# A change to a kernel

A Trainium2 kernel in Tile for eight cores. Each change is traced through the code before it is run; then its result is given, and at the end why.

## The inputs

From the reference program:

~~~python
D_MODEL = 2048
BATCH = 1
SEQ = 256
DEPTH = 1
RMS_EPS = 1e-6
ATTN_HEADS = 16
ATTN_HEAD_DIM = 128
Q_LORA = 512
KV_LORA = 256
IDX_HEADS = 16
IDX_DIM = 64
INDEX_TOPK = 256
Q_BLOCK = 128
SSM_EXPAND = 2
SSM_INNER = SSM_EXPAND * D_MODEL
SSM_HEAD_DIM = 64
SSM_HEADS = SSM_INNER // SSM_HEAD_DIM
SSM_GROUPS = 8
SSM_HEADS_PER_GROUP = SSM_HEADS // SSM_GROUPS
SSM_STATE = 128
SSM_CONV = 4
SSM_CONV_DIM = SSM_INNER + 2 * SSM_GROUPS * SSM_STATE
SSM_CHUNK = 256
PEER_HEADS = 8
PEER_NKEYS = 128
PEER_EXPERTS = PEER_NKEYS * PEER_NKEYS
PEER_KEY_DIM = 128
PEER_TOPK = 16
PEER_BLOCK = 128
IN_WIDTHS = (Q_LORA, KV_LORA, IDX_DIM, IDX_HEADS, SSM_INNER, SSM_CONV_DIM, SSM_HEADS, D_MODEL, D_MODEL)
IN_WIDTH = sum(IN_WIDTHS)
IN_OFFSETS = tuple(int(o) for o in np.cumsum(IN_WIDTHS)[:-1])
kernel_name = "hybrid_dsa_mamba2_peer_block"
~~~

The reference program's inputs, by name, type and shape, before any split over the cores:

~~~text
x: bfloat16 [1, 256, 2048]
g_norm1: bfloat16 [1, 2048]
w_in: bfloat16 [1, 2048, 15248]
g_cq: bfloat16 [1, 512]
g_ckv: bfloat16 [1, 256]
w_uq: bfloat16 [1, 512, 2048]
w_ukv: bfloat16 [1, 256, 4096]
g_qn: bfloat16 [1, 128]
g_kn: bfloat16 [1, 128]
w_iq: bfloat16 [1, 512, 1024]
w_o_attn: bfloat16 [1, 2048, 2048]
conv_w: bfloat16 [1, 4, 6144]
conv_b: bfloat16 [1, 6144]
dt_bias: bfloat16 [1, 64]
a_log: bfloat16 [1, 64]
d_skip: bfloat16 [1, 64]
g_ssm: bfloat16 [1, 4096]
w_o_ssm: bfloat16 [1, 4096, 2048]
w_out: bfloat16 [1, 2048, 2048]
g_norm2: bfloat16 [1, 2048]
w_peer_q: bfloat16 [1, 2048, 2048]
peer_keys: bfloat16 [1, 8, 2, 128, 128]
peer_u: bfloat16 [1, 16384, 2048]
peer_v: bfloat16 [1, 16384, 2048]
~~~

## The kernel

This version passes the check below. Parts that the changes do not touch are left out, as marked.

~~~python
import ml_dtypes
import numpy as np
from concourse import bass, mybir
BF = mybir.dt.bfloat16
F32 = mybir.dt.float32
U32 = mybir.dt.uint32
ALU = mybir.AluOpType
ACT = mybir.ActivationFunctionType
AX = mybir.AxisListType
G8 = [list(range(8))]
EIGHT = ("core_a", "core_b", "hbm")
EPS = 1e-6
NEG = -1.0e30
SENT = -3.0e38
KB = 1024
# ... lines 16 to 29 left out
        for tt in range(2):
# ... lines 31 to 51 left out
def kernel(tc, ins, outs):
    nc = tc.nc
    V, S, P, T, SY = nc.vector, nc.scalar, nc.gpsimd, nc.tensor, nc.sync
# ... lines 55 to 59 left out
    with tc.manual_schedule(engines={mybir.EngineType.PE, mybir.EngineType.DVE, mybir.EngineType.Activation, mybir.EngineType.Pool}), tc.sbuf_pool(name="small", bufs=1) as sm, tc.sbuf_pool(name="arena", bufs=1) as ar, \
            tc.psum_pool(name="pa", bufs=3) as ppa, tc.psum_pool(name="pf", bufs=5) as ppf:
        def at(shape, dtype, off, name, bufs=1):
            return ar.tile(shape, dtype, name=name, offset=off, bufs=bufs)
        def pa(shape, dtype=F32):
            return ppa.tile(shape, dtype, name="pa", tag="pa")
        def pf(shape, dtype=F32):
            return ppf.tile(shape, dtype, name="pf", tag="pf")
# ... lines 68 to 74 left out
        class Region:
            def __init__(self, lo, hi):
                self.cur, self.hi = lo, hi
            def __call__(self, shape, dtype, name, bufs=1):
# ... lines 79 to 81 left out
                assert self.cur <= self.hi, (name, self.cur, self.hi)
# ... lines 83 to 86 left out
        def ld(out, in_, depth=3, behind=None):
            i = SY.dma_start(out=out, in_=in_).ins
            if behind is not None:
# ... lines 90 to 94 left out
            chain.append(i)
            return i
        RA = Region(0, 64 * KB)
        RM = Region(152 * KB, 184 * KB)
# ... lines 99 to 105 left out
        call = [RA([128, 848], F32, f"call{tt}") for tt in range(2)]
        constb = sm.tile([128, constb_np.shape[1]], BF, name="constb")
        S.dma_start(out=constb[:, 0:256], in_=constb_d[:, 0:256])
# ... lines 109 to 115 left out
        for tt in range(2):
# ... lines 117 to 119 left out
        S.dma_start(out=vecs[0:16, :], in_=ins["g_norm1"][0, :].rearrange("(k p) -> k p", p=128))
# ... lines 121 to 126 left out
        S.activation(warm[:], onesb[:], ACT.Exp)
        mhalf = sm.tile([128, 8], F32, name="mhalf")
        V.memset(mhalf[:], -0.5)
# ... lines 130 to 142 left out
        P.dma_start(out=vecs[36:40, :], in_=cw[0, :, bass.ds(pid * 128 + 4096, 128)])
        P.dma_start(out=vecs[40:41, :], in_=cb[0:1, bass.ds(pid * 128 + 4096, 128)])
        P.dma_start(out=vecs[41:45, :], in_=cw[0, :, bass.ds(pid * 128 + 5120, 128)])
        P.dma_start(out=vecs[45:46, :], in_=cb[0:1, bass.ds(pid * 128 + 5120, 128)])
# ... lines 147 to 149 left out
        P.dma_start(out=vecs[32:36, :], in_=cb[0, bass.ds(pid * 512, 512)].rearrange("(c p) -> c p", p=128))
        g2b = sm.tile([128, 2], BF, name="g2b")
        P.dma_start(out=vecs[46:50, :], in_=ins["g_cq"][0, :].rearrange("(c p) -> c p", p=128))
        P.dma_start(out=vecs[50:52, :], in_=ins["g_ckv"][0, :].rearrange("(c p) -> c p", p=128))
        e1_block = tc.collective(replica_groups=G8, shared_outs=[call[tt][:].rearrange("p (r c) -> p r c", r=8) for tt in range(2)], sems=1)
# ... lines 155 to 160 left out
        cdiag0 = RM.cur
        cdiag = RM([128, 6, 4, 128], BF, "cdiag")
        dch = RM([128, 256], BF, "dch")
        V.memset(dch[:], 0.0)
        cins = [RM([128, 259], BF, f"cin{i}") for i in range(6)]
        for i in range(6):
            V.memset(cins[i][:, 0:3], 0.0)
        bct = RM([128, 2, 256], BF, "bct")
        xsT = RM([128, 4, 256], BF, "xsT")
# ... lines 170 to 187 left out
        hT = at([128, 16, 256], BF, 144 * KB, "hT")
# ... lines 189 to 192 left out
        xb = [[pf([128, 8, 128], BF) for _ in range(2)] for _ in range(2)]
        for tt in range(2):
            for k in range(16):
                T.transpose(xb[tt][k // 8][:, k % 8, :], xt[tt][:, k * 128:(k + 1) * 128], identb)
            if tt == 0:
# ... lines 198 to 202 left out
                V.tensor_copy(g1b[:], gps[:].unsqueeze(2).to_broadcast([128, 16, 2]))
                V.tensor_copy(g1T[:], gps[:])
                S.activation(junk[:], xt[0][:], ACT.Square, accum_out=ssq[:, 0:1])
        def gmul(k):
            pair = lambda t: t[:, k].rearrange("p k (c u) -> p k c u", u=2)
            V.tensor_tensor(pair(wgh), pair(wc), g1b[:, k].unsqueeze(2).to_broadcast([128, 8, 53, 2]), ALU.mult)
            for h in range(2):
                kh = slice(k.start + 4 * h, k.start + 4 * h + 4)
                P.tensor_tensor(wgf[:, kh], wc[:, kh], g1T[:, kh].unsqueeze(2).to_broadcast([128, 4, 106]), ALU.mult)
        def hts(lo, hi):
            for k in range(lo, hi):
                V.tensor_scalar(hT[:, k, :], xT[:, k, :], g1T[:, k:k + 1], None, ALU.mult)
# ... lines 215 to 220 left out
        S.activation(junk2[:], xt[1][:], ACT.Square, accum_out=ssq[:, 1:2])
        V.tensor_tensor(wgl[:, 8:12], wgf[:, 8:12], wgh[:, 8:12], ALU.subtract)
        ms = sm.tile([128, 2], F32, name="ms")
        V.tensor_scalar(ms[:], ssq[:], 1.0 / 2048, EPS, ALU.mult, ALU.add)
        V.tensor_tensor(wgl[:, 12:16], wgf[:, 12:16], wgh[:, 12:16], ALU.subtract)
        lat = [pa([128, 106]) for _ in range(2)]
        vps = pf([128, 52], BF)
# ... lines 228 to 231 left out
        rst = sm.tile([128, 2], F32, name="rst")
        P.tensor_tensor(rst[:], ms[:], mhalf[:, 0:2], ALU.pow)
# ... lines 234 to 236 left out
        def cdiags(*ii, eng=None):
            for i in ii:
                for j in range(4):
                    if eng is None:
                        S.activation(cdiag[:, i, j, :], identb, ACT.Copy, scale=vT[:, ccol(i, j):ccol(i, j) + 1])
# ... lines 242 to 244 left out
        def htsa(lo, hi):
            for k in range(lo, hi):
                S.activation(hT[:, k, :], xT[:, k, :], ACT.Copy, scale=g1T[:, k:k + 1])
        htsa(11, 13)
        def bcast_diag(col2, eng=None):
            diag = sm.tile([128, 2, 128], F32, name="diag")
            for tt in range(2):
                if eng is None:
                    V.tensor_scalar(diag[:, tt, :], ident, col2[:, tt:tt + 1], None, ALU.mult)
                else:
                    eng.activation(diag[:, tt, :], ident, ACT.Copy, scale=col2[:, tt:tt + 1])
# ... lines 256 to 261 left out
        for tt in range(2):
            gate_e1 = V.tensor_scalar(cm[tt][:], lat[tt][:], rst[:, tt:tt + 1], None, ALU.mult)
        call8 = [call[tt][:].rearrange("p (r c) -> p r c", r=8) for tt in range(2)]
        e1.wait_inc(e1.sems[0], sum(e1.remote_dma_broadcast_einops(call8[tt], cm[tt][:], remote_sem=e1.sems[0], repeat="R p f -> S p R f") for tt in range(2)), acquire=call8)
        e1_block.__exit__(None, None, None)
        dg = bcast_diag(rst, S)
# ... lines 268 to 286 left out
        for nm, n in (("g_qn", 128), ("g_kn", 128), ("g_ssm", 512), ("d_skip", 8)):
            rv[nm] = rowv[:, o:o + n]
            rows.append((rv[nm], ins[nm][0:1, :].to_broadcast([128, n])))
            o += n
        xown = RM([128, 2, 256], BF, "xown")
        rows.append((xown[:], x_d[0, :, bass.ds(pid * 256, 256)].rearrange("(t p) c -> p t c", p=128)))
        wz = [at([128, 8, 512], BF, (88 + 8 * i) * KB, f"wz{i}") for i in range(2)]
        big = [(wuq[:], ins["w_uq"][0].rearrange("(k p) c -> p k c", p=128)), (wukv[:], ins["w_ukv"][0].rearrange("(k p) c -> p k c", p=128))]
        for i in range(4):
            big.append((wz[i // 2][:, 4 * (i % 2):4 * (i % 2) + 4, :], w_in[0, 512 * i:512 * i + 512, bass.ds(pid * 512 + 848, 512)].rearrange("(k p) c -> p k c", p=128)))
# ... lines 297 to 309 left out
            for g in range(4):
                ld(un[j][32 * g:32 * g + 32], ins["peer_u"][0, j * 128:(j + 1) * 128, 512 * g:512 * g + 512].rearrange("(m k) d -> k m d", k=32),
                   depth=8, behind=behind)
        def utrans(*jj):
            for j in jj:
                uT[j] = at([128, 8, 128, 2], BF, int((nat[j - 1] if j else 28) * KB), f"uT{j}")
                src = un[j][:].rearrange("p m d -> p (m d)").bitcast(U32).rearrange("p (m h b i) -> p m b h i", m=4, h=2, b=8)
                dst = uT[j][:].rearrange("p b e z -> p (b e z)").bitcast(U32).rearrange("p (b m k) -> p m b k", b=8, m=4)
                for m in range(4):
                    V.transpose(dst[:, m], src[:, m])
        uload(0)
        uload(1)
        woa = at([128, 16, 256], BF, 80 * KB, "woa")
        for q in range(2):
            ld(woa[:, 8 * q:8 * q + 8, :], ins["w_o_attn"][0, 1024 * q:1024 * q + 1024, :].rearrange("(k p) c -> p k c", p=128), depth=8 if q == 0 else 5)
        def proj(i, lo=0, hi=16, b=None):
            if b is None:
                b = pf([128, 256])
            for k in range(lo, hi):
                lw = wbc[i - 4][:, k, :] if i >= 4 else wxs[i // 2][:, k, (i % 2) * 128:(i % 2 + 1) * 128]
                T.matmul(b[:], lhsT=lw, rhs=hT[:, k, :], start=(k == 0), stop=(k == 15))
            return b
        def cin(i, b):
            V.tensor_tensor(cins[i][:, 3:259], b[:], rstb[:], ALU.mult)
        def conv(i):
            c = pf([128, 256])
            for j in range(4):
                T.matmul(c[:], lhsT=cdiag[:, i, j, :], rhs=cins[i][:, j:j + 256], start=(j == 0), stop=(j == 3))
            return c
        def silu(i, c):
            cc = ccol(i, 4)
            S.activation(bct[:, i - 4, :] if i >= 4 else xsT[:, i, :], c[:], ACT.Silu, bias=vT[:, cc:cc + 1])
        def table(func):
            S.activation(warm[:], onesb[:], func)
        def cqscale(cc, hi=True, lo=True):
            d, g, b = (cqT, gqc, cqp[cc // 2][:, cc % 2, :]) if cc < 4 else (ckT, gkc, ckp[:, cc - 4, :])
            c = cc % 4
            if hi:
                S.activation(d[0][:, c, :], b, ACT.Copy, scale=g[:, c:c + 1])
            if lo:
                V.scalar_tensor_tensor(d[1][:, c, :], b, g[:, c:c + 1], d[0][:, c, :], ALU.mult, ALU.subtract)
        def ctrans(c0):
            b = (pf if c0 < 512 else pa)([128, 2, 256])
            for c in range(2):
                for tt in range(2):
                    T.transpose(b[:, c, tt * 128:(tt + 1) * 128], call[tt][:, c0 + c * 128:c0 + (c + 1) * 128], ident)
            return b
        p0 = proj(0)
        rbp = bcast_mm(dg)
        rstb = sm.tile([128, 256], F32, name="rstb")
        V.tensor_copy(rstb[:], rbp[:])
        cin(0, p0)
        dtp = pf([128, 2, 8])
        dtk = sm.tile([128, 2, 8], F32, name="dtk")
        for tt in range(2):
            for k in range(16):
                T.matmul(dtp[:, tt, :], lhsT=hT[:, k, tt * 128:(tt + 1) * 128], rhs=wdt[:, k, :], start=(k == 0), stop=(k == 15))
        for tt in range(2):
            V.tensor_scalar(dtk[:, tt, :], dtp[:, tt, :], rst[:, tt:tt + 1], None, ALU.mult)
        p1 = proj(1, 0, 8)
        cdiags(0, eng=V)
        def convp(i):
            t = [at([128, 256], F32, (130 + j) * KB, f"cp{i}_{j}") for j in range(4)]
            for j in range(4):
                S.activation(t[j][:], cins[i][:, j:j + 256], ACT.Copy, scale=vT[:, ccol(i, j):ccol(i, j) + 1])
            P.tensor_tensor(t[0][:], t[0][:], t[1][:], ALU.add)
            P.tensor_tensor(t[2][:], t[2][:], t[3][:], ALU.add)
            P.tensor_tensor(t[0][:], t[0][:], t[2][:], ALU.add)
            return t[0]
        ssc = sm.tile([128, 2, 2], F32, name="ssc")
        cj = RA([128, 512], BF, "cj")
        rsc = sm.tile([128, 2], F32, name="rsc")
        epsr = sm.tile([128, 2, 4], F32, name="epsr")
        WG = Region(WG0, WG0 + 18 * KB)
        cqT = [WG([128, 4, 256], BF, f"cqT{i}") for i in range(2)]
        ckT = [WG([128, 2, 256], BF, f"ckT{i}") for i in range(2)]
        kxT = [WG([128, 256], BF, f"kxT{i}") for i in range(2)]
        kx2 = [WG([128, 2, 64], F32, f"kx2_{tt}") for tt in range(2)]
        csf = WG([128, 4, 32], F32, "csf")
        csT = [RA([128, 4, 32], BF, f"csT{i}") for i in range(2)]
# ... lines 390 to 395 stand in the diff
                            cqp[q][:].rearrange("p c (t n) -> p c t n", t=2)[:, :, :, bass.ds(pid * 16, 16)],
                            gqc[:, 2 * q:2 * q + 2].unsqueeze(2).unsqueeze(3).to_broadcast([128, 2, 2, 16]), ALU.mult)
        V.tensor_copy(csT[0][:], csf[:])
        V.tensor_tensor(csT[1][:], csf[:], csT[0][:], ALU.subtract)
        kxp = pa([128, 256])
        for tt in range(2):
            T.transpose(kxp[:, tt * 128:(tt + 1) * 128], kx2[tt][:].rearrange("p a c -> p (a c)"), ident)
        dtt = pf([8, 256])
        for tt in range(2):
            T.transpose(dtt[:, tt * 128:(tt + 1) * 128], dtk[:, tt, :], ident)
        wb = pa([128, 16])
        for tt in range(2):
            T.matmul(wb[:], lhsT=selx[:, tt, :], rhs=call[tt][:, 832:848], start=(tt == 0), stop=(tt == 1))
        proj(1, 8, 16, p1)
        hvf = sm.tile([8, 4], F32, name="hvf")
        V.tensor_copy(dcm[:, 1, :], dtt[:])
        S.copy(kxT[0][:], kxp[:])
        V.tensor_tensor(kxT[1][:], kxp[:], kxT[0][:], ALU.subtract)
        for cc in range(4):
            cqscale(cc)
        P.tensor_copy(hvf[:, 0:2], hv[:])
        wm = sm.tile([128, 2, 2, 4], F32, name="wm")
        w4 = sm.tile([128, 4], F32, name="w4")
# ... lines 419 to 424 stand in the diff
            for i in range(2):
                for k in range(4):
                    T.matmul(qb[:, h, :], lhsT=wiq[:, k, h * 128:(h + 1) * 128], rhs=csT[i][:, k, :], start=(n == 0), stop=(n == 7))
                    n += 1
        qiT = [RA([128, 8, 32], BF, f"qiT{i}") for i in range(2)]
        S.copy(qiT[0][:], qb[:])
        V.tensor_tensor(qiT[1][:], qb[:], qiT[0][:], ALU.subtract)
        p2 = proj(2, 0, 8)
        S.activation(hvf[:, 2:3], hvf[:, 1:2], ACT.Exp)
        S.activation(dcm[:, 2, :], dcm[:, 1, :], ACT.Abs, bias=hvf[:, 0:1])
        S.activation(dcm[:, 2, :], dcm[:, 2, :], ACT.Exp, scale=-1.0)
        P.tensor_scalar(dcm[:, 3, :], dcm[:, 1, :], hvf[:, 0:1], 0.0, ALU.add, ALU.max)
        nat[6], nat[7] = wuqo, RA.cur / KB
        rls = [RA([128, 256], F32, f"rl{i}") for i in range(2)] + [at([128, 256], F32, (128 + i) * KB, f"rl{2 + i}") for i in range(2)]
        def ilogits(i):
            z, g = i // 2, i % 2
            b = pa([128, 256])
            for n, (a, kk) in enumerate(((0, 0), (1, 0), (0, 1))):
                T.matmul(b[:], lhsT=qiT[a][64 * z:64 * z + 64, 4 * g:4 * g + 4, :].rearrange("p h q -> p (h q)"), rhs=kxT[kk][64 * z:64 * z + 64, :], start=(n == 0), stop=(n == 2))
            V.tensor_scalar(rls[i][:], b[:], 0.0, w4[:, i:i + 1], ALU.max, ALU.mult)
        ilogits(0)
        ilogits(1)
        cdiags(1, eng=V)
        cin(1, p1)
        proj(2, 8, 16, p2)
        ilogits(2)
        ilogits(3)
        c0 = conv(0)
        c1 = conv(1)
        V.tensor_tensor(rls[0][:], rls[0][:], rls[1][:], ALU.add)
        V.tensor_tensor(rls[2][:], rls[2][:], rls[3][:], ALU.add)
        V.tensor_tensor(rls[0][:], rls[0][:], rls[2][:], ALU.add)
        S.activation(dcm[:, 2, :], dcm[:, 2, :], ACT.Ln, bias=1.0)
        table(ACT.Silu)
        silu(0, c0)
        silu(1, c1)
        cin(2, p2)
        p3 = proj(3, 0, 8)
        scp = pa([32, 256])
        T.matmul(scp[:], lhsT=fold, rhs=rls[0][:], start=True, stop=True)
        work = RA([32, 256], F32, "work")
        m8 = sm.tile([32, 8], F32, name="m8")
        V.scalar_tensor_tensor(work[:], nonc, NEG, scp[:], ALU.mult, ALU.add)
        proj(3, 8, 16, p3)
        P.tensor_tensor(dcm[:, 0, :], dcm[:, 2, :], dcm[:, 3, :], ALU.add)
        P.tensor_scalar(dcm[:, 2, :], dcm[:, 0, :], hvf[:, 2:3], -1.0, ALU.mult, ALU.mult)
        def topk():
            for _ in range(8):
                V.max(m8[:], work[:])
                yield
                V.match_replace(work[:], m8[:], work[:], SENT)
                yield
        tk = topk()
        def step(n=1):
            for _ in range(n):
                next(tk, None)
        a2 = convp(2)
        silu(2, a2)
        step(3)
        V.tensor_tensor_scan(dcm[:, 1, :], dcm[:, 4, :], dcm[:, 2, :], 0.0, ALU.mult, ALU.add)
        V.tensor_copy(dch[0:8, :], dcm[:, 1, :])
        P.tensor_tensor(dcm[:, 2, :], dcm[:, 1, :], dch[0:8, :], ALU.subtract)
        dcl = RA([8, 256], BF, "dcl")
        P.tensor_copy(dcl[:], dcm[:, 2, :])
        P.tensor_tensor(dch[64:72, :], dcm[:, 2, :], dcl[:], ALU.subtract)
        S.copy(dch[32:40, :], dcl[:])
        step(1)
        cin(3, p3)
        step(2)
        ckp = ctrans(512)
        p4 = proj(4)
        cin(4, p4)
        step(1)
        cqscale(4)
        step(1)
        cqscale(5)
        step(1)
        dps = pf([128, 2, 2, 8])
        for tt in range(2):
            for w in range(2):
                T.transpose(dps[:, tt, w, :], dcm[:, w, tt * 128:(tt + 1) * 128], ident[0:8, 0:8])
# ... lines 506 to 520 stand in the diff
        m01 = RA([32, 256], BF, "m01")
# ... lines 522 to 547 stand in the diff
        cbs = RM([128, 3, 128], BF, "cbs")
        S.copy(cbs[:], cbp[:])
        ex = sm.tile([128, 2, 8], F32, name="ex")
        V.tensor_tensor(ex[:, 0, :], c0b[:], dct[:, 0, 1, :], ALU.subtract)
        V.tensor_tensor(ex[:, 1, :], dct[:, 1, 1, :], c0b[:], ALU.subtract)
        S.activation(ex[:], ex[:], ACT.Exp)
        gq = sm.tile([128, 128], F32, name="gq")
        V.tensor_scalar(gq[:], rv["g_qn"], 128.0 ** -0.5, None, ALU.mult)
        V.tensor_tensor(ex[:, 0, :], ex[:, 0, :], dct[:, 0, 0, :], ALU.mult)
        ss8 = sm.tile([128, 2, 4], F32, name="ss8")
        qkn0 = RA.cur
        qkn = [RA([128, 4, 128], F32, f"qkn{tt}") for tt in range(2)]
        vv = RA([128, 2, 2, 128], BF, "vv")
        rs8 = sm.tile([128, 2, 4], F32, name="rs8")
        def qkv(tt):
            qp = pa([128, 2, 128])
            n = 0
            for i in range(2):
                for k in range(4):
                    T.matmul(qp[:].rearrange("p j d -> p (j d)"), lhsT=cqT[i][:, k, tt * 128:(tt + 1) * 128], rhs=wuq[:, k, :], start=(n == 0), stop=(n == 7))
                    n += 1
            kp = pf([128, 2, 2, 128])
            n = 0
            for i in range(2):
                for k in range(2):
                    kv = slice(0, 2 - i)
                    T.matmul(kp[:, :, kv, :], lhsT=ckT[i][:, k, tt * 128:(tt + 1) * 128], rhs=wukv[:, k, :].rearrange("p (j a d) -> p j a d", j=2, a=2)[:, :, kv, :], start=(n == 0), stop=(n == 3))
                    n += 1
            return qp, kp
        def qkss(tt, qp, kp):
            for j in range(2):
                S.activation(cj[:, 0:128], qp[:, j, :], ACT.Square, accum_out=ss8[:, tt, j:j + 1], scale=128.0 ** -0.5)
            for j in range(2):
                S.activation(cj[:, 0:128], kp[:, j, 0, :], ACT.Square, accum_out=ss8[:, tt, 2 + j:3 + j], scale=128.0 ** -0.5)
            S.activation(vv[:, tt], kp[:, :, 1, :], ACT.Copy, scale=rsc[:, tt:tt + 1])
            V.tensor_tensor(rs8[:, tt, :], ss8[:, tt, :], epsr[:, tt, :], ALU.add)
            P.tensor_tensor(rs8[:, tt, :], rs8[:, tt, :], mhalf[:, 0:4], ALU.pow)
        def qknorm(tt, qp, kp):
            for j in range(2):
                V.scalar_tensor_tensor(qkn[tt][:, j, :], qp[:, j, :], rs8[:, tt, j:j + 1], gq[:], ALU.mult, ALU.mult)
            for j in range(2):
                V.scalar_tensor_tensor(qkn[tt][:, 2 + j, :], kp[:, j, 0, :], rs8[:, tt, 2 + j:3 + j], rv["g_kn"], ALU.mult, ALU.mult)
        qk0 = qkv(0)
        wd = [RM([128, 8, 128], BF, f"wd{tt}") for tt in range(2)]
        V.tensor_tensor(wd[0][:], dec[:, 0], cbs[:, 0:1, :].to_broadcast([128, 8, 128]), ALU.mult)
        qk1 = qkv(1)
        V.tensor_tensor(wd[1][:], dec[:, 1], cbs[:, 1:2, :].to_broadcast([128, 8, 128]), ALU.mult)
        qkss(0, *qk0)
        qknorm(0, *qk0)
# ... lines 597 to 611 stand in the diff
                b = pf([128, 256])
            for k in range(lo, hi):
                T.matmul(b[:], lhsT=wg[i // 2][:, k, (i % 2) * 128:(i % 2 + 1) * 128], rhs=hT[:, k, :], start=(k == 0), stop=(k == 15))
            return b
        def gtanh(i, b):
            V.tensor_tensor(thg[:, i, :], b[:], rstb[:], ALU.mult)
            S.activation(thg[:, i, :], thg[:, i, :], ACT.Tanh, scale=0.5)
        qkT = [RA([128, 4, 256], BF, f"qkT{i}") for i in range(2)]
        assert RA.cur <= 60 * KB, RA.cur / KB
        def qkt(w):
            b = pa([128, 2, 256])
            for j in range(2):
                for tt in range(2):
                    T.transpose(b[:, j, tt * 128:(tt + 1) * 128], qkn[tt][:, 2 * w + j, :], ident)
            S.copy(qkT[0][:, 2 * w:2 * w + 2, :], b[:])
            V.tensor_tensor(qkT[1][:, 2 * w:2 * w + 2, :], b[:], qkT[0][:, 2 * w:2 * w + 2, :], ALU.subtract)
        ssy = sm.tile([128, 2], F32, name="ssy")
        RZ = Region(128 * KB, 136 * KB)
        y2 = [RZ([128, 512], F32, f"y2_{tt}") for tt in range(2)]
        yj = RZ([128, 512], F32, "yj")
        msy = sm.tile([128, 2], F32, name="msy")
        rsy = sm.tile([128, 2], F32, name="rsy")
        RY = Region(cdiag0, cdiag0 + 6 * KB)
        ysT = [RY([128, 4, 128], BF, f"ysT{tt}") for tt in range(2)]
        yns = [RY([128, 512], BF, f"yn{tt}") for tt in range(2)]
        def yout(tt):
            yp = pf([128, 512])
            for h in range(8):
                T.matmul(yp[:, h * 64:(h + 1) * 64], lhsT=wd[tt][:, h, :], rhs=xdt[tt][:, h, :], start=(h == 0), stop=False)
            T.matmul(yp[:], lhsT=identb, rhs=xd[tt][:].rearrange("p h e -> p (h e)"), start=False, stop=True)
            return yp
        def ysq(tt):
            S.activation(yj[:], y2[tt][:], ACT.Square, accum_out=ssy[:, tt:tt + 1])
        def ypow(tt):
            V.tensor_scalar(msy[:, tt:tt + 1], ssy[:, tt:tt + 1], 1.0 / 512, EPS, ALU.mult, ALU.add)
            P.tensor_tensor(rsy[:, tt:tt + 1], msy[:, tt:tt + 1], mhalf[:, 0:1], ALU.pow)
        def ynorm(tt):
            V.scalar_tensor_tensor(yns[tt][:], y2[tt][:], rsy[:, tt:tt + 1], rv["g_ssm"], ALU.mult, ALU.mult)
        def ytrans(tt):
            b = pf([128, 4, 128], BF)
            for c in range(4):
                T.transpose(b[:, c, :], yns[tt][:, c * 128:(c + 1) * 128], identb)
            return S.copy(ysT[tt][:], b[:])
        atT = sm.tile([128, 2, 256], BF, name="atT")
        lg = [at([128, 2, 256], F32, qkn0 + tt * 2 * KB, f"lg{tt}") for tt in range(2)]
        pb = [at([128, 2, 256], BF, WG0 + (10 + tt) * KB, f"pb{tt}") for tt in range(2)]
        mx = [sm.tile([128, 3, 2], F32, name=f"mx{tt}") for tt in range(2)]
        def attout(tt):
            pT = at([128, 2, 2, 128], BF, WG0 + (8 + tt) * KB, f"pT{tt}")
            tb = pa([128, 2, 2, 128], BF)
            for j in range(2):
                for st in range(tt + 1):
                    T.transpose(tb[:, j, st, :], pb[tt][:, j, st * 128:(st + 1) * 128], identb)
            S.copy(pT[:, :, 0:tt + 1, :], tb[:, :, 0:tt + 1, :])
            return pT
        def attout2(tt, pT):
            ob = pa([128, 2, 128])
            for j in range(2):
# ... lines 670 to 676 stand in the diff
        xdt = [at([128, 8, 64], BF, (140 + st) * KB, f"xdt{st}") for st in range(3)]
        xd = [RM([128, 8, 64], BF, f"xd{st}") for st in range(2)]
        for st in range(2):
            xp = pf([128, 512], BF)
            for c in range(4):
                T.transpose(xp[:, c * 128:(c + 1) * 128], xsT[:, c, st * 128:(st + 1) * 128], identb)
            S.copy(xtok[st][:].rearrange("p h e -> p (h e)"), xp[:])
        qknorm(1, *qk1)
        for st in range(2):
            V.tensor_tensor(xdt[st][:], xtok[st][:], dct[:, st, 0, :].unsqueeze(2).to_broadcast([128, 8, 64]), ALU.mult)
            P.tensor_tensor(xd[st][:], xtok[st][:], rv["d_skip"].unsqueeze(2).to_broadcast([128, 8, 64]), ALU.mult)
        V.tensor_tensor(xdt[2][:], xtok[0][:], ex[:, 0, :].unsqueeze(2).to_broadcast([128, 8, 64]), ALU.mult)
        keys = sm.tile([128, 2, 128], BF, name="keys")
        ld(keys[:], ins["peer_keys"][0, 0].rearrange("c k d -> k c d"))
        for j in range(2, 5):
            uload(j)
        aall = at([128, 8, 512], BF, WG0, "aall")
        sall = at([128, 8, 2, 4, 128], BF, 12 * KB, "sall")
        with tc.collective(replica_groups=G8, shared_outs=[aall[:], sall[:, :, 0], sall[:, :, 1]], sems=3, stream="m") as cc:
            def e3a():
                n = cc.remote_dma_broadcast_einops(aall[:], atT[:].rearrange("p j t -> p (j t)"), remote_sem=cc.sems[2], repeat="R p f -> S p R f")
                cc.wait_inc(cc.sems[2], n, acquire=[aall[:]])
            def e3(tt):
# ... lines 700 to 713 stand in the diff
                b = pa([128, 2, 256])
                for j in range(2):
                    for n, (a, kk) in enumerate(((0, 0), (1, 0), (0, 1))):
                        T.matmul(b[:, j, 0:sl], lhsT=qkT[a][:, j, tt * 128:(tt + 1) * 128], rhs=qkT[kk][:, 2 + j, 0:sl], start=(n == 0), stop=(n == 2))
                lgb.append(b)
            for tt in range(2):
                sl = 128 * (tt + 1)
                V.scalar_tensor_tensor(lg[tt][:, :, 0:sl], mall[:, tt:tt + 1, 0:sl].to_broadcast([128, 2, sl]), NEG, lgb[tt][:, :, 0:sl], ALU.mult, ALU.add)
                V.tensor_reduce(mx[tt][:, 0, :], lg[tt][:, :, 0:sl], AX.X, ALU.max, negate=True)
                for j in range(2):
                    S.activation(lg[tt][:, j, 0:sl], lg[tt][:, j, 0:sl], ACT.Exp, bias=mx[tt][:, 0, j:j + 1], accum_out=mx[tt][:, 1, j:j + 1])
            def probs(tt):
                sl = 128 * (tt + 1)
                V.reciprocal(mx[tt][:, 2, :], mx[tt][:, 1, :])
                for j in range(2):
                    V.tensor_scalar(pb[tt][:, j, 0:sl], lg[tt][:, j, 0:sl], mx[tt][:, 2, j:j + 1], None, ALU.mult)
            yp0 = yout(0)
            yp1 = yout(1)
# ... lines 732 to 738 stand in the diff
            yo = at([128, 8, 64], F32, dcmo, "yo")
            yof = yo[:].rearrange("p h e -> p (h e)")
            V.tensor_tensor(yo[:], op[:], ex[:, 1, :].unsqueeze(2).to_broadcast([128, 8, 64]), ALU.mult)
            pT0, pT1 = attout(0), attout(1)
# ... lines 743 to 749 stand in the diff
            gate(1, 8, 16, g1)
            e3a()
            ysq(1)
            ypow(1)
            gtanh(0, g0)
            ytrans(0)
            e3(0)
            ynorm(1)
            gtanh(1, g1)
            g2_ = gate(2)
            gate_e3 = ytrans(1)
            e3(1)
        gtanh(2, g2_)
        utrans(1)
        g3 = gate(3)
        gtanh(3, g3)
        utrans(2)
        xTown = sm.tile([128, 2, 2, 128], BF, name="xTown")
        xps = pf([128, 2, 2, 128], BF)
        for tt in range(2):
            xz = xown[:, tt, :].rearrange("p (c z) -> p z c", z=2)
            for z in range(2):
                T.transpose(xps[:, tt, z, :], xz[:, z, :], identb)
        S.copy(xTown[:], xps[:])
        wout = at([128, 16, 256], BF, 176 * KB, "wout")
        for q in range(2):
            ld(wout[:, 8 * q:8 * q + 8, :], ins["w_out"][0, 1024 * q:1024 * q + 1024, :].rearrange("(k p) c -> p k c", p=128), depth=8, behind=gate_e3 if q == 0 else None)
        wpq = at([128, 16, 256], BF, 168 * KB, "wpq")
        wpqv = ins["w_peer_q"][0].rearrange("(r b i z) c -> r i b (z c)", r=8, b=8, i=16)
        uload(5)
        def ldwpq(r, behind=None):
            ld(wpq[16 * r:16 * r + 16].rearrange("p (b z) c -> p b (z c)", z=2), wpqv[r], depth=8, behind=behind)
        for r in range(8):
            ldwpq(r)
        RX = Region(8 * KB, 12 * KB)
        RS = Region(84 * KB, 86 * KB)
        mxall = [at([128, 8, 2, 128], BF, (160 + 4 * tt) * KB, f"mxall{tt}") for tt in range(2)]
        xall = at([128, 2, 8, 2, 128], BF, 152 * KB, "xall")
        halves = [slice(128 * tt, 128 * tt + 128) for tt in range(2)]
        def oattn(tt):
            b = pf([128, 2, 128])
            for mc in range(2):
                for k in range(16):
                    T.matmul(b[:, mc, :], lhsT=woa[:, k, mc * 128:(mc + 1) * 128], rhs=aall[:, k // 2, (k % 2) * 256 + 128 * tt:(k % 2) * 256 + 128 * tt + 128], start=(k == 0), stop=(k == 15))
            tg = thg[:, 0:2, halves[tt]]
            V.scalar_tensor_tensor(tg, tg, 1.0, b[:], ALU.add, ALU.mult)
        def ossm(tt):
            last = []
            for mc in range(2):
                b = pf([128, 128])
                for k in range(32):
                    T.matmul(b[:], lhsT=wos[:, k, mc * 128:(mc + 1) * 128], rhs=sall[:, k // 4, tt, k % 4, :], start=(k == 0), stop=(k == 31))
                tg = thg[:, 2 + mc, halves[tt]]
                V.scalar_tensor_tensor(tg, tg, 1.0, b[:], ALU.add, ALU.mult)
                last.append(V.tensor_tensor(mix[tt][:, mc], thg[:, mc, halves[tt]], tg, ALU.add))
            return last[1]
        mix = [RX([128, 2, 128], BF, f"mix{tt}") for tt in range(2)]
        x1T = [sm.tile([128, 2, 128], F32, name=f"x1T{tt}") for tt in range(2)]
        x1g = [RX([128, 2, 128], BF, f"x1g{tt}") for tt in range(2)]
        sq = [RX([128, 2, 128], BF, f"sq{tt}") for tt in range(2)]
        s8 = [RS([8, 128], F32, f"s8_{tt}") for tt in range(2)]
        srow = [RS([1, 128], F32, f"srow{tt}") for tt in range(2)]
        g2 = sm.tile([128, 2], F32, name="g2")
        V.tensor_copy(g2[:], g2b[:])
        iob = sm.tile([128, 128, 2], BF, name="iob")
        V.tensor_copy(iob[:], iota.unsqueeze(2).to_broadcast([128, 128, 2]))
        def wo(tt):
            for z in range(2):
                b = pf([128, 128])
                for n in range(16):
                    k = 2 * (n % 8) + n // 8
                    T.matmul(b[:], lhsT=wout[:, k, :].rearrange("p (c z) -> p z c", z=2)[:, z, :], rhs=mxall[tt][:, k // 2, k % 2, :], start=(n == 0), stop=(n == 15))
                V.scalar_tensor_tensor(x1T[tt][:, z], b[:], 0.5, xTown[:, tt, z], ALU.mult, ALU.add)
                last = V.tensor_scalar(x1g[tt][:, z], x1T[tt][:, z], g2[:, z:z + 1], None, ALU.mult)
            S.activation(sq[tt][:], x1T[tt][:], ACT.Square)
            return last
        def wosum(tt):
            rb = pa([1, 128])
            for z in range(2):
                T.matmul(rb[:], lhsT=onesb[:], rhs=sq[tt][:, z, :], start=(z == 0), stop=(z == 1))
            S.copy(srow[tt][:], rb[:])
# ... lines 831 to 857 left out
        def rms2(tt):
            rp = pa([128, 1])
            T.matmul(rp[:], lhsT=s8[tt][:], rhs=ones[0:8, 0:1], start=True, stop=True)
            V.tensor_scalar(ms2[:, tt:tt + 1], rp[:], 1.0 / 2048, EPS, ALU.mult, ALU.add)
            P.tensor_tensor(rst2[:, tt:tt + 1], ms2[:, tt:tt + 1], mhalf[:, 0:1], ALU.pow)
        def scores(tt):
# ... lines 864 to 867 left out
            S.activation(scs[tt][:], b[:], ACT.Copy, scale=rst2[:, tt:tt + 1])
        with tc.collective(replica_groups=G8, shared_outs=[xall[:, tt, :, z] for tt in range(2) for z in range(2)] + [t[:] for t in s8], sems=6, stream="y") as cc:
# ... lines 870 to 880 left out
            kb = pf([128, 2, 128], BF)
# ... lines 882 to 901 left out
        def unit(j, tt=None):
            if ub[j // 2] is None:
                ub[j // 2] = pf([128, 2, 256])
            b = ub[j // 2]
            o, r = (slice(0, 256), slice(0, 2)) if tt is None else (halves[tt], tt)
# ... lines 907 to 911 left out
        def unitdone(jp):
            rb = rstb2[:].unsqueeze(1).to_broadcast([128, 2, 256])
            if jp < 6:
                S.copy(uts[jp % 2][:], ub[jp][:])
                P.tensor_tensor(uts[jp % 2][:], uts[jp % 2][:], rb, ALU.mult)
            else:
                V.tensor_tensor(uts[jp % 2][:], ub[jp][:], rb, ALU.mult)
# ... lines 919 to 926 left out
        def route(tt):
# ... lines 928 to 943 left out
            V.tensor_tensor(cand[:], s16[:, 0, :].unsqueeze(2).to_broadcast([128, 16, 16]),
                            s16[:, 1:2, :].to_broadcast([128, 16, 16]), ALU.add)
# ... lines 946 to 964 left out
            S.activation(tp[:], tp[:], ACT.Exp, bias=ng[:, 0:1], accum_out=ng[:, 1:2])
# ... lines 966 to 973 left out
            for c in cc2:
                V.tensor_tensor(eqs[c][:], hlf[:, c, :].unsqueeze(2).to_broadcast([128, 16, 16]),
                                iota[:, 0:16].unsqueeze(1).to_broadcast([128, 16, 16]), ALU.is_equal)
            yield
            for c in cc2:
                P.tensor_tensor(eqs[c][:], eqs[c][:], i16f[:, c:c + 1, :].to_broadcast([128, 16, 16]), ALU.mult)
            yield
            for c in cc2:
                V.tensor_reduce(res[tt][:, 1 + c, :], eqs[c][:], AX.X, ALU.add)
# ... lines 983 to 1002 left out
        def onehots(tt):
            tv = [rts[tt][:, c, :].rearrange("p (t u) -> p t u", u=2).unsqueeze(2).to_broadcast([128, 8, 128, 2]) for c in range(3)]
            io = iob[:].unsqueeze(1).to_broadcast([128, 8, 128, 2])
# ... lines 1006 to 1010 left out
        def gates(tt, lo=0, hi=4):
            if lo == 0:
# ... lines 1013 to 1015 left out
            for q in range(lo, hi):
# ... lines 1017 to 1020 left out
            if hi == 4:
                a2a_in("r", [(gr[tt][:].rearrange("j r i p -> j r (i p)"), g[:].rearrange("j s i p -> j (s i p)"), "R j (S f) -> S j R f")])
        def finish_gates(tt, lo=0, hi=4):
            if lo == 0:
                gs[tt] = at([128, 16, 128], BF, (160 + 4 * tt) * KB, f"gs{tt}")
            for i in range(lo, hi):
# ... lines 1027 to 1115 left out
        def vchunk(i, q, mids=(), w=512):
            tt, d0, n = parts[i]
            w = min(n, w)
            b = pf([128, w])
# ... lines 1120 to 1125 left out
        def reduce(i, q):
# ... lines 1127 to 1130 left out
            V.tensor_tensor(fin[i][:, q * w:q * w + w], fb[:], x1o[1][:].rearrange("p r f -> p (r f)")[:, d0 + q * w:d0 + q * w + w], ALU.add)
        def red(i, q):
            return lambda: reduce(i, q)
        def vsum(i):
            V.tensor_reduce(fsum[i][:], yrv[i][:].rearrange("q r f -> q f r"), AX.X, ALU.add)
            V.tensor_tensor(fin[i][:], fsum[i][:], x1q[i][:], ALU.add)
# ... lines 1137 to 1169 left out
        for i, (tt, d0, n) in list(enumerate(parts))[2:]:
            SY.dma_start(out=out[0, tt * 128:(tt + 1) * 128, d0:d0 + n], in_=fall[i][:])
~~~

## The check

Each version is built for the chip and then run in the instruction-level simulator with its race detector on. The run must end, and the outputs must be finite and agree with the reference within bounds. A version can fail by a data race, a semaphore race, a deadlock, NaN or inf, wrong values, a read of memory that it has not written, or a refusal by the build. The simulator fills memory that was never written with NaN and refuses most reads of bytes that still belong to an earlier tile. Tile gives a tile its slot at its first write; tiles of one tag take their slots in the order in which the code first writes them, while other ready work may be reordered; a deadlock over slots is found when the kernel is built.

## Change 1, to the kernel above

~~~diff
--- before.py
+++ after.py
@@ -390,6 +390,10 @@
         gqc, gkc = vT[:, 46:50], vT[:, 50:52]
         for tt in range(2):
             S.copy(kx2[tt][:], call[tt][:, 768:832].unsqueeze(1).to_broadcast([128, 2, 64]))
+        for tt in range(2):
+            S.activation(cj[:], call[tt][:, 0:512], ACT.Square, accum_out=ssc[:, 0, tt:tt + 1], scale=512.0 ** -0.5)
+        for tt in range(2):
+            S.activation(cj[:, 0:256], call[tt][:, 512:768], ACT.Square, accum_out=ssc[:, 1, tt:tt + 1], scale=256.0 ** -0.5)
         cqp = [ctrans(0), ctrans(256)]
         for q in range(2):
             V.tensor_tensor(csf[:, 2 * q:2 * q + 2, :].rearrange("p c (t i) -> p c t i", t=2),
@@ -419,6 +423,12 @@
         for z in range(2):
             V.tensor_tensor(wm[:, z], wb[:].rearrange("p (g a z) -> p z g a", g=2, a=4)[:, z], hm.unsqueeze(1).to_broadcast([128, 2, 4]), ALU.mult)
         V.tensor_reduce(w4[:], wm[:].rearrange("p z g a -> p (z g) a"), AX.X, ALU.add)
+        V.tensor_scalar(rsc[:], ssc[:, 1], EPS, None, ALU.add)
+        P.tensor_tensor(rsc[:], rsc[:], mhalf[:, 0:2], ALU.pow)
+        for w in range(2):
+            V.tensor_scalar(epsr[:, :, 2 * w:2 * w + 2], ssc[:, w].unsqueeze(2).to_broadcast([128, 2, 2]), EPS, EPS * EPS, ALU.mult, ALU.add)
+        rsth = sm.tile([128, 2], F32, name="rsth")
+        V.tensor_scalar(rsth[:], rst[:], 0.5, None, ALU.mult)
         qb = pa([128, 8, 32])
         for h in range(8):
             n = 0
@@ -506,15 +516,11 @@
         dct = sm.tile([128, 2, 2, 8], F32, name="dct")
         V.tensor_copy(dct[:], dps[:])
         a3 = convp(3)
-        silu(3, a3)
         step(1)
-        for tt in range(2):
-            S.activation(cj[:], call[tt][:, 0:512], ACT.Square, accum_out=ssc[:, 0, tt:tt + 1], scale=512.0 ** -0.5)
         p5 = proj(5)
         c4 = conv(4)
         silu(4, c4)
-        for tt in range(2):
-            S.activation(cj[:, 0:256], call[tt][:, 512:768], ACT.Square, accum_out=ssc[:, 1, tt:tt + 1], scale=256.0 ** -0.5)
+        silu(3, a3)
         step(1)
         cin(5, p5)
         step(16)
@@ -522,26 +528,47 @@
         V.scalar_tensor_tensor(m01[:], work[:], -2.0e38, nonc, ALU.is_ge, ALU.max)
         mall = sm.tile([128, 2, 256], BF, name="mall")
         allgather([(mall[:, tt, :], m01[16 * tt:16 * tt + 16, :]) for tt in range(2)], "R p f -> S (R p) f")
-        V.tensor_scalar(rsc[:], ssc[:, 1], EPS, None, ALU.add)
-        P.tensor_tensor(rsc[:], rsc[:], mhalf[:, 0:2], ALU.pow)
-        for w in range(2):
-            V.tensor_scalar(epsr[:, :, 2 * w:2 * w + 2], ssc[:, w].unsqueeze(2).to_broadcast([128, 2, 2]), EPS, EPS * EPS, ALU.mult, ALU.add)
+        z2 = [RM([128, 512], F32, f"z2_{tt}") for tt in range(2)]
+        def zproj(tt, lo=0, hi=16, zp=None):
+            if zp is None:
+                zp = pf([128, 512])
+            for k in range(lo, hi):
+                T.matmul(zp[:], lhsT=hT[:, k, tt * 128:(tt + 1) * 128], rhs=wz[k // 8][:, k % 8, :], start=(k == 0), stop=(k == 15))
+            return zp
+        def zgate(tt, zp):
+            S.activation(z2[tt][:], zp[:], ACT.Tanh, scale=rsth[:, tt:tt + 1])
+        def zgate2(tt, zp):
+            V.scalar_tensor_tensor(z2[tt][:], z2[tt][:], 1.0, zp[:], ALU.add, ALU.mult)
         c0b = sm.tile([128, 8], F32, name="c0b")
         dif = at([128, 2, 8, 128], F32, 128 * KB, "dif")
         dec = at([128, 2, 8, 128], BF, 136 * KB, "dec")
-        for hp in range(4):
+        rb = []
+        def rowsum(hp):
             b = pf([128, 2, 256])
             for i in range(2):
                 T.matmul(b[:, i, :], lhsT=selrow[0:72, 2 * hp + i, :], rhs=dch[0:72, :], start=True, stop=False)
                 T.matmul(b[:, i, :], lhsT=identb, rhs=tri2, start=False, stop=True)
-            if hp == 0:
+            if hp == 1:
                 c5 = conv(5)
                 silu(5, c5)
                 table(ACT.Exp)
+            rb.append(b)
+        def decay(hp):
+            b = rb[hp]
             V.tensor_copy(c0b[:, 2 * hp:2 * hp + 2], b[:, :, 127])
             V.tensor_tensor(dif[:, :, 2 * hp:2 * hp + 2, :].rearrange("p t h u -> p h t u"), b[:].rearrange("p h (t u) -> p h t u", t=2),
                             dct[:, :, 1, 2 * hp:2 * hp + 2].rearrange("p t h -> p h t").unsqueeze(3).to_broadcast([128, 2, 2, 128]), ALU.subtract)
             S.activation(dec[:, :, 2 * hp:2 * hp + 2, :], dif[:, :, 2 * hp:2 * hp + 2, :], ACT.Exp)
+        rowsum(0)
+        rowsum(1)
+        zp0 = zproj(0)
+        decay(0)
+        decay(1)
+        zgate(0, zp0)
+        for hp in range(2, 4):
+            rowsum(hp)
+            decay(hp)
+        zgate2(0, zp0)
         cbp = pf([128, 3, 128])
         for i, (s, t) in enumerate(((0, 0), (1, 1), (0, 1))):
             T.matmul(cbp[:, i, :], lhsT=bct[:, 0, s * 128:(s + 1) * 128], rhs=bct[:, 1, t * 128:(t + 1) * 128], start=True, stop=True)
@@ -597,15 +624,6 @@
         wos = at([128, 32, 256], BF, 64 * KB, "wos")
         for q in range(4):
             ld(wos[:, 8 * q:8 * q + 8, :], ins["w_o_ssm"][0, 1024 * q:1024 * q + 1024, :].rearrange("(k p) c -> p k c", p=128))
-        z2 = [RM([128, 512], F32, f"z2_{tt}") for tt in range(2)]
-        def zproj(tt, lo=0, hi=16, zp=None):
-            if zp is None:
-                zp = pf([128, 512])
-            for k in range(lo, hi):
-                T.matmul(zp[:], lhsT=hT[:, k, tt * 128:(tt + 1) * 128], rhs=wz[k // 8][:, k % 8, :], start=(k == 0), stop=(k == 15))
-            return zp
-        def zgate(tt, zp):
-            S.activation(z2[tt][:], zp[:], ACT.Silu, scale=rst[:, tt:tt + 1])
         thg = at([128, 4, 256], F32, 60 * KB, "thg")
         def gate(i, lo=0, hi=16, b=None):
             if b is None:
@@ -670,7 +688,6 @@
                 for st in range(tt + 1):
                     T.matmul(ob[:, j, :], lhsT=vv[:, st, j, :], rhs=pT[:, j, st, :], start=(st == 0), stop=(st == tt))
             return S.copy(atT[:, :, tt * 128:(tt + 1) * 128], ob[:])
-        zp0 = zproj(0)
         qkss(1, *qk1)
         utrans(0)
         xtok = [RM([128, 8, 64], BF, f"xtok{st}") for st in range(2)]
@@ -700,14 +717,12 @@
                 n = cc.remote_dma_broadcast_einops(sall[:, :, tt].rearrange("p r c t -> p r (c t)"), ysT[tt][:].rearrange("p c t -> p (c t)"),
                                                    remote_sem=cc.sems[tt], repeat="R p f -> S p R f")
                 cc.wait_inc(cc.sems[tt], n, acquire=[sall[:, :, tt]])
-            table(ACT.Silu)
-            zgate(0, zp0)
             zp1 = zproj(1, 0, 8)
             qkt(0)
             qkt(1)
             zproj(1, 8, 16, zp1)
             zgate(1, zp1)
-            table(ACT.Exp)
+            zgate2(1, zp1)
             lgb = []
             for tt in range(2):
                 sl = 128 * (tt + 1)
@@ -732,7 +747,7 @@
             op = pf([128, 8, 64])
             T.matmul(op[:].rearrange("p h e -> p (h e)"), lhsT=cbs[:, 2, :], rhs=xdt[2][:].rearrange("p h e -> p (h e)"), start=True, stop=True)
             probs(0)
-            V.tensor_tensor(y2[0][:], z2[0][:], yp0[:], ALU.mult)
+            V.scalar_tensor_tensor(y2[0][:], z2[0][:], rsth[:, 0:1], yp0[:], ALU.mult, ALU.mult)
             ysq(0)
             probs(1)
             g0 = gate(0)
@@ -743,7 +758,7 @@
             ypow(0)
             V.tensor_tensor(yof, yof, yp1[:], ALU.add)
             ynorm(0)
-            V.tensor_tensor(y2[1][:], z2[1][:], yof, ALU.mult)
+            V.scalar_tensor_tensor(y2[1][:], z2[1][:], rsth[:, 1:2], yof, ALU.mult, ALU.mult)
             g1 = gate(1, 0, 8)
             attout2(0, pT0)
             gate_a = attout2(1, pT1)
~~~

### Trace

1. The diff, hunk by hunk.
 - Hunk 1 adds four ScalarE `Square` activations, reading `call` and writing `cj` and `ssc`, before `cqp`.
 - Hunk 2 moves the `rsc` and `epsr` arithmetic up behind `w4`, and adds `rsth` (`sm`, [128,2] F32).
 - Hunk 3 deletes the old squares and moves `silu(3, a3)` behind `silu(4, c4)`.
 - Hunk 4 deletes the old `rsc`/`epsr` lines, allocates `z2` in `RM` earlier, splits the decay loop into `rowsum` and `decay`, and moves `zproj(0)` up. The gate becomes Tanh plus `zgate2`.
 - Hunks 5 and 6 delete the old `z2`/`zproj`/`zgate` definitions and the old `zp0`.
 - Hunk 7 drops both `table` calls and the late `zgate(0, zp0)`, and adds `zgate2(1, zp1)`.
 - Hunks 8 and 9 form `y2` with `scalar_tensor_tensor`, using `rsth`.

2. Is the new gate the same function? The old one was silu(u) with u = zp·rst. Now `z2` = tanh(zp·rst/2), from `scale=rsth[:, tt:tt + 1]`. `zgate2` then makes (tanh + 1)·zp. The `y2` line multiplies by `rsth` = rst/2 and by the scan output. The product is (1 + tanh(u/2))·(u/2)·y, and u·sigmoid(u) = (u/2)(1 + tanh(u/2)). Both consumers were rewritten: `y2[0]` with column 0:1 and `y2[1]` with column 1:2. The factor 1/2 appears exactly once in the scaling, so the values agree.

3. Are the operands legal? `zgate2` takes `z2` from SBUF and `zp` from PSUM. `y2[0]` takes `z2` (SBUF) and `yp0` (PSUM). `y2[1]` takes `z2` and `yof`, both in SBUF on all 128 partitions. The Trainium skill's PSUM page allows a VectorE instruction at most one tensor input from PSUM; each of these has one or none. The in-place `zgate2` reads and writes the same elements of a 512-column F32 tile, with identical access patterns. ScalarE reading `zp` with a [128,1] scale is an ordinary activation.

4. Do the moved squares read written data? `call` is filled by the first collective, whose `e1.wait_inc(..., acquire=call8)` stands well above, and `kx2` copies already read `call` just before. `cj` and `ssc` are allocated before this point. Trip tt=0 writes `ssc[:,0,0]`, tt=1 writes `ssc[:,0,1]`, and the second loop fills `ssc[:,1,0:2]`. All four cells are set before `V.tensor_scalar(rsc[:], ssc[:, 1], ...)`. `cj` is scratch written only by ScalarE here. `rst` was computed much earlier, so `rsth` is sound.

5. Can moving the `rsc` pow form a cycle among in-order queues? GpSimd's order is `hvf` copy, `rsc` pow, then the `dcm` work. The pow waits on VectorE's `rsc`, which waits on ScalarE's squares, which need only `call`. In that span ScalarE next copies `kxT`, which needs `kxp` from TensorE and `kx2`. No edge points back to the pow. The later user, the `vv` scaling, still comes after it in `qkss`.

6. `silu(3, a3)` now follows `silu(4, c4)`. `a3` occupies 130 KB and `dif` covers 128 to 136 KB. `dif` is first written in `decay(0)` on VectorE, so that write must wait for ScalarE's `silu(3)`. ScalarE reaches it after `silu(4)`, which needs `conv(4)`. That needs `cin(4)`, issued on VectorE long before, and TensorE's `p5`. `p5` needs a bank, not a `decay`. The chain ends, and `xsT[:, 3, :]` is still written before the `xp` transposes.

7. Do the `pf` banks run out? There are five. The first writes run in code order: b0 (0), b1 (1), c5 (2), zp0 (3), b2 (4), b3 (5), cbp (6), kp0 (7), kp1 (8), xp0 (9), xp1 (10), zp1 (11), yp0 (12), yp1 (13), op (14).
 - For b0 to zp0, the preceding `dps`, `p5` and `c4` are drained by the `dct` copy, `cin(5)` and `silu(4)`, all earlier in code.
 - At most b0, b1, c5 and zp0 are held together, leaving a fifth bank for b2.
 - b3, cbp and kp0 have three banks to take: b0's, freed by `decay(0)`, b1's, freed by `decay(1)`, and c5's, freed by `silu(5)`.
 - kp1 may need zp0's bank. `zgate2(0, zp0)` stands before `cbp` on VectorE and needs only `zgate(0)`, which sits on ScalarE before the last decays.
 - xp0 and xp1 can take the banks of b2 and b3, freed by `decay(2)` and `decay(3)`.

8. Could VectorE block before freeing zp0? Its order is decay 0, 1, 2, 3, then `zgate2(0)`. `decay(2)` needs rowsum 2, queued on TensorE behind `zproj(0)`, which needs `hT` and `wz`. Rowsum 2 takes the free fifth bank, and rowsum 3 can take a bank from decay 0 or 1. Nothing there waits on `zgate2`. ScalarE runs `silu(5)`, `table(ACT.Exp)`, exps 0 and 1, Tanh, exps 2 and 3; each input precedes it in code.

9. Tail of the pool: zp1 (11) can take cbp's bank, drained by the `cbs` copy. yp0 can take kp0's, released by `qkss(0)`/`qknorm(0)`. yp1 can take kp1's, released by `qkss(1)` and `qknorm(1)`. op can take xp0's, drained by `S.copy`. `zgate2(1)` frees zp1 before the `lg` operations on VectorE. `zp0` is now taken and released earlier in code than before, ahead of `cbp`, which only eases this stretch.

10. Does moving `z2` in `RM` break space or aliasing? `z2` is 2 × 2 KB either way. `Region` is a running cursor, and the set of `RM` requests is the same, so with equal padding the end is the same. `cbs`, `wd`, `xtok` and `xd` slide up by 4 KB, staying apart from one another. `RY` lies over `cdiag0` plus 6 KB, which is `cdiag` itself, unmoved; its `conv(5)` reads precede `ysT` in code. `wout` (176 KB), `wpq` (168 KB), `xall` and `mxall` come after the printed uses, so their writes wait on the old tiles in the forward direction.

11. Are `wz` contents ready for the earlier `zproj(0)`? The loads are entries of `big`; the lines that issue them are left out. No printed tile lies over 88 to 104 KB between the old and new position, and the read depends on whatever load wrote the tile. `hT` is complete, since the projections already read it.

12. Names and tables: `rb` at kernel level is a list; `wosum` and `unitdone` bind their own local `rb`. `c5` is consumed inside `rowsum`. `zproj`, `zgate` and `rsth` are defined before use, and the old definitions are gone. `selrow`, `tri2`, `dch` and `dct` precede `rowsum(0)`. The removed `table(ACT.Silu)`/`table(ACT.Exp)` calls write only `warm`; the Trainium skill's ScalarE page puts exp and tanh in one set and says the back end places loads where needed.

13. `decay` bodies are the old ones with `b = rb[hp]`. Trips 0, 1, 2 and 3 each append before indexing, so `rb[3]` exists when `decay(3)` runs. `c0b` columns 0 to 7 are filled before `ex` reads them.

14. Weighing: no fault was found. The riskiest new access is `zp0`, held across the decay chain while rowsums 2 and 3 need banks. It is closed by `decay(0)` and `decay(1)` standing before `rowsum(2)`, and by `zgate2(0, zp0)` standing before `cbp`. Residual doubt lies in the left-out load lines and in the space in `sm`. The forecast is a pass.

Verdict before the run: it passes the check (chance of passing: 88 in 100).

### Result

The version passed the check.

## Why change 1 passed

A near version deadlocked:

~~~text
concourse.bass_interp.DeadlockException: Deadlock detected!
Tile zth_833 (needed by I-877, InstActivation from kernel.py::540) is waiting for a slot of tag 'offset=141312 bytes=2048 bufs=1 align_bytes=32' of pool 'arena' (bufs=1); live tiles on the bytes of that tag's free slots: dec_836.
Tile pf_1006 (needed by I-1007, InstMatmult from kernel.py::700) is waiting for a slot of tag 'pf' (without tag= or offset=, a tile's tag is its name) of pool 'pf' (bufs=5); all of that tag's slots are held by pf_1000, pf_854, pf_895, pf_922, pf_939.
[cut]
~~~

From that version to this one:

~~~diff
--- before.py
+++ after.py
@@ -530,5 +530,4 @@
         allgather([(mall[:, tt, :], m01[16 * tt:16 * tt + 16, :]) for tt in range(2)], "R p f -> S (R p) f")
         z2 = [RM([128, 512], F32, f"z2_{tt}") for tt in range(2)]
-        zth = at([128, 512], F32, 138 * KB, "zth")
         def zproj(tt, lo=0, hi=16, zp=None):
             if zp is None:
@@ -538,7 +537,7 @@
             return zp
         def zgate(tt, zp):
-            S.activation(zth[:], zp[:], ACT.Tanh, scale=rsth[:, tt:tt + 1])
+            S.activation(z2[tt][:], zp[:], ACT.Tanh, scale=rsth[:, tt:tt + 1])
         def zgate2(tt, zp):
-            V.scalar_tensor_tensor(z2[tt][:], zth[:], 1.0, zp[:], ALU.add, ALU.mult)
+            V.scalar_tensor_tensor(z2[tt][:], z2[tt][:], 1.0, zp[:], ALU.add, ALU.mult)
         c0b = sm.tile([128, 8], F32, name="c0b")
         dif = at([128, 2, 8, 128], F32, 128 * KB, "dif")
~~~

The Tanh of `zgate(0, zp0)` stands on ScalarE's in-order queue between the exponentials of `decay(1)` and `decay(2)`, so its output needs bytes that nothing live holds at that point. This version writes `z2[tt]`, taken from `RM`, a cursor from 152 KB to 184 KB whose tiles come one after another.

The near version wrote `zth = at([128, 512], F32, 138 * KB, "zth")`. That is offset 141312 and 2048 bytes, as in the message. `dec` starts at 136 KB and holds 2·8·128 bf16 values, 4096 bytes, so it runs to 140 KB and covers `zth` entirely. The message names `dec_836` as the live tile.

`dec` is free only after the `wd` multiplications have read it. They need `decay(2)` and `decay(3)`, whose `Exp` activations queue on ScalarE behind the blocked Tanh (likely I-877). That closes the cycle. The `pf` line is likely a consequence: blocked readers keep all five slots held; the message does not say which tile is `zp0`.

The deciding rule comes from the message (a tile waits for live tiles on its bytes) together with `tc.manual_schedule`, whose `engines` list Activation, so that ScalarE's instructions keep the order written. The build found the deadlock, so no program reached a chip.

The trace in hindsight. The forecast was right. Steps 7 and 8 carry it for the `pf` slots and ScalarE's order: `zp0` is released by `zgate2` before `cbp`, and nothing in the decay chain waits on `zgate2`. Step 10 covers the Tanh's destination only through the `RM` cursor; no step sets it against `dec`, which is live at that moment and is what the near version hit.

Step 10 is false in "`cbs`, `wd`, `xtok` and `xd` slide up by 4 KB": the old `z2` was taken after `wd` and before `xtok`, so only `cbs` and `wd` move, and `xtok` and `xd` keep their place.

Step 11 rested on left-out load lines, and step 10 on the left-out body of `Region`. The pass settles those doubts and the `sm` space as far as build and simulator show.

To carry over. When an activation is moved between instructions that fill a tile piece by piece on the same in-order engine, check that its output bytes lie outside that tile and every other tile whose release needs later instructions of that engine.
